# A change to a kernel

A Trainium2 kernel in Tile. Each change is traced through the code before it is run; then its result is given, and at the end why.

## The inputs

From the reference program:

~~~python
D_MODEL = 2048
BATCH = 1
SEQ = 256
DEPTH = 1
DEC_BATCH = 8
DEC_SEQ = 4
PAST_LEN = 2048
PAGE_SIZE = 128
N_META = 16
D_FF = 256 * ((8 * D_MODEL // 3 + 255) // 256)
W_POOL = D_MODEL // 2
W_SSM = D_MODEL // 2
POOL_WINDOWS = (2, 4, 8, 16)
N_POOL_GROUPS = len(POOL_WINDOWS)
POOL_GW = W_POOL // N_POOL_GROUPS
POOL_HIST = max(POOL_WINDOWS) - 1
SSM_GS = 16
N_SSM_GROUPS = W_SSM // SSM_GS
SSM_STATE = 64
W_IN = W_POOL + W_SSM + 2 * D_MODEL
RMS_EPS = 1e-6
kernel_name = "gated_pool_s5_macaron_decoder_step"
~~~

The reference program's inputs, by name, type and shape:

~~~text
x_prompt: float32 [1, 256, 2048]
x_sample: float32 [8, 4, 2048]
state_pool: float32 [1, 8, 15, 1024]
state_ssm_re: float32 [1, 8, 64, 64]
state_ssm_im: float32 [1, 8, 64, 64]
meta_tokens: float32 [16, 2048]
norm_ffn1: float32 [1, 2048]
ffn1_w_gate: float32 [1, 2048, 5632]
ffn1_w_up: float32 [1, 2048, 5632]
ffn1_w_down: float32 [1, 5632, 2048]
norm_mix: float32 [1, 2048]
w_in: float32 [1, 2048, 6144]
b_gate: float32 [1, 4096]
pool_w: float32 [1, 4, 256, 256]
pool_scale: float32 [1, 1024]
ssm_lambda_re: float32 [1, 64, 64]
ssm_lambda_im: float32 [1, 64, 64]
ssm_log_dt: float32 [1, 64]
ssm_b_re: float32 [1, 64, 64, 16]
ssm_b_im: float32 [1, 64, 64, 16]
ssm_c_re: float32 [1, 64, 16, 64]
ssm_c_im: float32 [1, 64, 16, 64]
ssm_d: float32 [1, 1024]
glu_w: float32 [1, 1024, 1024]
glu_b: float32 [1, 1024]
w_branch_a: float32 [1, 1024, 2048]
w_branch_b: float32 [1, 1024, 2048]
w_out: float32 [1, 2048, 2048]
norm_ffn2: float32 [1, 2048]
ffn2_w_gate: float32 [1, 2048, 5632]
ffn2_w_up: float32 [1, 2048, 5632]
ffn2_w_down: float32 [1, 5632, 2048]
final_norm: float32 [2048]
~~~

## The kernel

This version passes the check below. Parts that the changes do not touch are left out, as marked.

~~~python
import math
from contextlib import ExitStack
import concourse.bass as bass
import concourse.tile as tile
from concourse import mybir
from concourse.masks import make_identity
from concourse._compat import with_exitstack
F32 = mybir.dt.float32
F32R = mybir.dt.float32r
I32 = mybir.dt.int32
AF = mybir.ActivationFunctionType
ALU = mybir.AluOpType
PSUM = bass.MemoryType.PSUM
DRAM = bass.MemoryType.DRAM
P = 128
D = 2048
KD = D // P
DFF = 5632
NF = DFF // P
NMETA = 16
NPR = 256
NB = 8
NS = 4
NT = NMETA + NPR + NB * NS
NL = NT - NMETA
S0 = NMETA + NPR
EPS = 1e-6
FC = 4
KC = 4
AHEAD = 2
RAW = 4
SETRATE = 1.0
MIXRATE = 2.2
WP = 1024
KW = WP // P
HIST = 15
WINDOWS = (2, 4, 8, 16)
NJ = 32
JB = 2
NA = S0 // 16
NTV = 16 + NA
PAUSE = 2
BUFS = 6
KUFS = 6
MAGIC = 12582912.0
RSQRT_BITS = 1597463007.0 - 2147483648.0
TOK = [(0, 128), (128, 128), (256, 48)]
VROWS = {"norm_ffn1": (0, 16), "norm_mix": (16, 16), "norm_ffn2": (32, 16), "final_norm": (48, 16),
         "b_gate": (64, 32), "pool_scale": (96, 8), "ssm_d": (104, 8), "glu_b": (112, 8)}
def host_consts():
    import numpy as np
# ... lines 52 to 61 left out
    for b in range(NB):
        s[b, S0 + b * NS] = s[NB + b, S0 + b * NS] = 1.0
    return {"consts": c, "starts": s}
class Ctx:
    pass
def nm(g, s):
    g.uid += 1
    return f"{s}_{g.uid}"
def weight_order():
    def cols(name, c0, kd):
        return [(name, k0, KC, c0) for k0 in range(0, kd, KC)]
    def ffn_order(i):
        out = []
        down = lambda c: [(f"ffn{i}_w_down", c * FC, FC, q * 256) for q in range(8)]
        for p in range(NF // 2):
            out += cols(f"ffn{i}_w_gate", p * 256, KD) + cols(f"ffn{i}_w_up", p * 256, KD)
            if p >= 3 and p % 2 == 1:
                out += down((p - 3) // 2)
        return out + down(NF // FC - 1)
    out = ffn_order(1)
    for p in range(KW // 2):
        out += cols("w_in", WP + p * 256, KD)
    for p in range(KW // 2):
        out += cols("w_in", p * 256, KD)
    out += [("pool_w", 0, 4, 0), ("pool_w", 4, 4, 0)]
    for p in range(KD // 2):
        out += cols("w_in", 2 * WP + p * 256, KD) + cols("w_branch_a", p * 256, KW)
    for p in range(KD // 2):
        out += cols("w_in", 2 * WP + D + p * 256, KD)
    for p in range(KW // 2):
        out += cols("glu_w", p * 256, KW)
    for p in range(KD // 2):
        out += cols("w_branch_b", p * 256, KW)
    for p in range(KD // 2):
        out += cols("w_out", p * 256, KD)
    return out + ffn_order(2)
class Weights:
    def __init__(self, g, pool):
        self.g, self.pool = g, pool
        self.order = weight_order()
        self.raw, self.parts = {}, {}
        self.loaded = self.cut = self.used = 0
    def load(self):
        if self.loaded >= len(self.order):
            return
        g, i = self.g, self.loaded
        name, k0, kk, c0 = self.order[i]
        if name == "pool_w":
            src = g.I[name][0].rearrange("g (k p) c -> p (g k) c", p=P)[:, k0:k0 + kk]
        else:
            src = g.I[name][0][k0 * P:(k0 + kk) * P, c0:c0 + 256].rearrange("(k p) c -> p k c", p=P)
        self.raw[i] = self.pool.tile([P, KC, 256], F32, tag="raw", name=nm(g, "raw"), bufs=RAW)
        g.nc.sync.dma_start(self.raw[i], src)
        self.loaded += 1
    def split(self):
        if self.cut >= len(self.order):
            return
        g, nc, i = self.g, self.g.nc, self.cut
        raw = self.raw.pop(i)
        hi = self.pool.tile([P, KC, 256], F32R, tag="whi", name=nm(g, "whi"), bufs=AHEAD + 1)
        nc.scalar.copy(hi, raw)
        lo = self.pool.tile([P, KC, 256], F32R, tag="wlo", name=nm(g, "wlo"), bufs=AHEAD + 1)
        nc.vector.tensor_tensor(lo, raw, hi.bitcast(F32), ALU.subtract)
        self.parts[i] = hi, lo
        self.cut += 1
    def take(self, *key):
        i = self.used
        assert self.order[i] == key, (self.order[i], key)
        while self.cut < min(i + 1 + AHEAD, len(self.order)):
            if self.loaded <= self.cut:
                self.load()
            self.split()
        while self.loaded < min(self.cut + RAW, len(self.order)):
            self.load()
        self.used += 1
        return self.parts.pop(i)
def setup(ctx, tc, I):
    g = Ctx()
    nc = tc.nc
    g.tc, g.nc, g.I = tc, nc, I
    g.uid = 0
    g.side, g.rate, g.owed, g.post, g.paused = None, 0, 0.0, [], False
    g.dram = ctx.enter_context(tc.tile_pool(name="dram", bufs=1, space=DRAM))
    g.const = ctx.enter_context(tc.tile_pool(name="const", bufs=1))
    g.w = Weights(g, ctx.enter_context(tc.tile_pool(name="wpool", bufs=2)))
    g.act = ctx.enter_context(tc.tile_pool(name="act", bufs=1))
    g.parts = {"X": (g.act, 2 * KD)}
    g.psum = ctx.enter_context(tc.tile_pool(name="psum", bufs=5, space=PSUM))
    g.psaux = ctx.enter_context(tc.tile_pool(name="psaux", bufs=3, space=PSUM))
    g.ident = g.const.tile([P, P], F32, name="ident")
    make_identity(nc, g.ident)
    g.ones = g.const.tile([P, P], F32, name="ones")
    nc.vector.memset(g.ones, 1.0)
    g.vec = g.const.tile([P, 120], F32, name="vec")
    g.hc = g.const.tile([P, NT + NTV + 2], F32, name="hc")
    g.isc = g.dram.tile([32, JB, NT], F32R, name="isc")
    return g
def load_vectors(g, pool):
    nc, I = g.nc, g.I
    vr = pool.tile([P, P], F32, name="vr")
    for name, (r0, n) in VROWS.items():
        src = I[name] if name == "final_norm" else I[name][0]
        nc.scalar.dma_start(vr[r0:r0 + n], src.rearrange("(k p) -> k p", p=P))
    ps = bank(g, "vt", aux=True)
    nc.tensor.transpose(ps[:, :120], vr[:120], g.ident[:120, :120])
    nc.vector.tensor_copy(g.vec, ps[:, :120])
    nc.gpsimd.dma_start(g.hc, I["consts"])
def vcol(g, name, i):
    c = VROWS[name][0] + i
    return g.vec[:, c:c + 1]
def step(g):
    post, g.post = g.post, []
    for f in post:
        f()
    g.owed += g.rate
    while g.owed >= 1.0:
        g.owed -= 1.0
        got = next(g.side, None) if g.side is not None else None
        if got is None:
            g.side = None
        if got == PAUSE:
            g.rate, g.owed, g.paused = 0, 0.0, True
def flush(g):
    post, g.post = g.post, []
    for f in post:
        f()
def drain(g):
    while g.side is not None:
        if next(g.side, None) is None:
            g.side = None
def mm3(g, ps, wh, wl, x, start, stop):
    mm = g.nc.tensor.matmul
    mm(ps, wh, x[0], start=start, stop=False)
    mm(ps, wh, x[1], start=False, stop=False)
    mm(ps, wl, x[0], start=False, stop=stop)
def bank(g, name, aux=False):
    return (g.psaux if aux else g.psum).tile([P, 512], F32, tag="ps", name=nm(g, name))
def part(g, which, n):
    pool, bufs = g.parts[which]
    return pool.tile([P, NT], F32R, tag=which, name=nm(g, which), bufs=bufs)[:, :n]
def split(g, src, n, which, scale=None):
    nc = g.nc
    hi, lo = part(g, which, n), part(g, which, n)
    if scale is None:
        nc.scalar.copy(hi, src)
        nc.vector.tensor_tensor(lo, src, hi.bitcast(F32), ALU.subtract)
    else:
        nc.scalar.activation(hi, src, AF.Copy, scale=scale)
        nc.vector.scalar_tensor_tensor(lo, src, scale, hi.bitcast(F32), ALU.mult, ALU.subtract)
    return hi, lo
class Norm:
    def __init__(self, g, gain, n, which):
        self.g, self.gain, self.n, self.which = g, gain, n, which
        self.x = []
        self.acc = None
        self.r = None
    def add(self, m, xt, add=None):
        self.x.append(split(self.g, xt, self.n, self.which, vcol(self.g, self.gain, m)))
        self.square(m, xt, add)
    def square(self, m, xt, add=None):
        g, n, nc = self.g, self.n, self.g.nc
        if m == 0:
            self.acc = g.act.tile([P, NT], F32, tag="acc", name=nm(g, "acc"))[:, :n]
            nc.scalar.activation(self.acc, xt, AF.Square)
        else:
            sq = g.act.tile([P, NT], F32, tag="sq", name=nm(g, "sq"), bufs=2)[:, :n]
            nc.scalar.activation(sq, xt, AF.Square)
            (add or nc.vector.tensor_tensor)(self.acc, self.acc, sq, ALU.add)
    def toks(self):
        return [(0, P), (P, P), (self.n - P, P)]
    def inverse(self):
        g, nc = self.g, self.g.nc
        ps = bank(g, "ss", aux=True)
        for i, (t0, tn) in enumerate(self.toks()):
            nc.tensor.matmul(ps[:, 2 * i:2 * i + 2], self.acc[:, t0:t0 + tn], g.ones[:, :2], start=True, stop=True)
        y = g.act.tile([P, 3], F32, tag="rt", name=nm(g, "rt"))
        rsqrt(g, y, ps[:, 0:6:2], [P, 3])
        dg = g.act.tile([P, 3, P], F32, tag="dg", name=nm(g, "dg"))
        nc.vector.tensor_tensor(dg, g.ident.unsqueeze(1).to_broadcast([P, 3, P]),
                                y.unsqueeze(2).to_broadcast([P, 3, P]), ALU.mult)
        pr = bank(g, "rb", aux=True)
        for i, (t0, tn) in enumerate(self.toks()):
            nc.tensor.matmul(pr[:, t0:t0 + tn], g.ones, dg[:, i], start=True, stop=True)
        return pr[:, :self.n]
    def finish(self):
        self.r = self.g.act.tile([P, NT], F32, tag="rs_y", name=nm(self.g, "rs_y"), bufs=1)[:, :self.n]
        self.g.nc.vector.tensor_copy(self.r, self.inverse())
    def scaled(self, xts, pool):
        g, n, nc = self.g, self.n, self.g.nc
        pr = self.inverse()
        for m, xt in enumerate(xts):
            xn = pool.tile([P, NT], F32, tag="gs", name=nm(g, "xn"), bufs=2)[:, :n]
            nc.vector.scalar_tensor_tensor(xn, xt, vcol(g, self.gain, m), pr, ALU.mult, ALU.mult)
            self.x.append(split(g, xn, n, self.which))
def rsqrt(g, y, src, shape):
    V = g.nc.vector
    v, t = (g.act.tile(shape, F32, tag=f"rv{i}", name=nm(g, "rv")) for i in range(2))
    q = g.act.tile(shape, I32, tag="rq", name=nm(g, "rq"))
    V.tensor_scalar(v, src, 1.0 / D, EPS, ALU.mult, ALU.add)
    V.tensor_scalar(q, v.bitcast(I32), -0.5, RSQRT_BITS, ALU.mult, ALU.add)
    V.tensor_scalar(v, v, 0.5, None, ALU.mult)
    cur = q.bitcast(F32)
    for _ in range(3):
        V.tensor_tensor(t, cur, cur, ALU.mult)
        V.tensor_tensor(t, t, v, ALU.mult)
        V.scalar_tensor_tensor(y, t, 1.5, cur, ALU.subtract, ALU.mult)
        cur = y
def load_x(g, tp, norm):
    nc, I = g.nc, g.I
    xp = I["x_prompt"][0]
    xs = I["x_sample"].rearrange("b s d -> (b s) d")
    Q = KC * P
    tks = []
    def fetch(c):
        cs = slice(c * Q, (c + 1) * Q)
        tk = [tp.tile([P, Q], F32, tag=f"tok{i}", name=nm(g, "tok"), bufs=2) for i in range(3)]
        nc.sync.dma_start(tk[0][0:NMETA], I["meta_tokens"][:, cs])
        nc.sync.dma_start(tk[0][NMETA:P], xp[0:P - NMETA, cs])
        nc.sync.dma_start(tk[1], xp[P - NMETA:2 * P - NMETA, cs])
        nc.sync.dma_start(tk[2][0:NMETA], xp[2 * P - NMETA:NPR, cs])
        nc.sync.dma_start(tk[2][NMETA:48], xs[:, cs])
        tks.append(tk)
    def turn(c):
        for f in range(KC):
            m = c * KC + f
            ps = bank(g, "tx", aux=True)
            for i, (t0, tn) in enumerate(TOK):
                nc.tensor.transpose(ps[:, t0:t0 + tn], tks[c][i][:tn, f * P:(f + 1) * P], g.ident[:tn, :tn])
            norm.add(m, ps[:, :NT], nc.gpsimd.tensor_tensor)
            nc.vector.tensor_copy(g.x[m], ps[:, :NT])
    return fetch, turn
def proj(g, name, c0, xs, n, kd, before=None):
    ps = [bank(g, "pj")[:, :n] for _ in range(2)]
    for k0 in range(0, kd, KC):
        if before is not None:
            before(k0 // KC)
        wh, wl = g.w.take(name, k0, KC, c0)
        for kk in range(KC):
            k = k0 + kk
            for f in range(2):
                fs = slice(f * P, (f + 1) * P)
                mm3(g, ps[f], wh[:, kk, fs], wl[:, kk, fs], xs[k], k == 0, k == kd - 1)
        step(g)
    return ps
def ffn(g, pool, norm, i, hpart, done, before=None):
    nc, n = g.nc, norm.n
    h = []
    nchunk = NF // FC
    def gate_up(p):
        gs = []
        pg = proj(g, f"ffn{i}_w_gate", p * 256, norm.x, n, KD, before if p == 0 else None)
        def gated():
            if norm.r is None:
                norm.finish()
            for ps in pg:
                t = pool.tile([P, NT], F32, tag="gs", name=nm(g, "gs"), bufs=2)[:, :n]
                nc.vector.tensor_tensor(t, ps, norm.r, ALU.mult)
                nc.scalar.activation(t, t, AF.Silu)
                gs.append(t)
        g.post.append(gated)
        pu = proj(g, f"ffn{i}_w_up", p * 256, norm.x, n, KD)
        def upped():
            for f, ps in enumerate(pu):
                us = pool.tile([P, NT], F32, tag="us", name=nm(g, "us"), bufs=2)[:, :n]
                nc.vector.tensor_tensor(us, ps, norm.r, ALU.mult)
                nc.vector.tensor_tensor(us, us, gs[f], ALU.mult)
                h.append(split(g, us, n, hpart))
        g.post.append(upped)
    def added(m, ps):
        xm = g.x[m][:, NT - n:]
        nc.vector.scalar_tensor_tensor(xm, ps, 0.5, xm, ALU.mult, ALU.add)
    def down(c):
        for q in range(8):
            wh, wl = g.w.take(f"ffn{i}_w_down", c * FC, FC, q * 256)
            for dd in range(2):
                ds_ = slice(dd * P, (dd + 1) * P)
# ... lines 338 to 340 left out
                def out(m=q * 2 + dd, ps=ps):
                    added(m, ps)
                    if c == nchunk - 1:
                        done(m)
                if dd == 0:
                    first = out
            step(g)
            g.post += [first, out]
    for p in range(NF // 2):
        gate_up(p)
        if p >= 3 and p % 2 == 1:
            down((p - 3) // 2)
    down(nchunk - 1)
def dexp(g, pool, dst, src):
    nc = g.nc
    shape = [P, NJ]
    a, n, q, rd = (pool.tile(shape, F32, tag=f"ex{i}", name=nm(g, "ex")) for i in range(4))
    ni = pool.tile(shape, I32, tag="exi", name=nm(g, "exi"))
    nc.vector.tensor_scalar(a, src, -100.0, 89.0, ALU.max, ALU.min)
    nc.vector.tensor_scalar(n, a, 1.4426950408889634, MAGIC, ALU.mult, ALU.add)
    nc.vector.tensor_scalar(n, n, MAGIC, -127.0, ALU.subtract, ALU.max)
    nc.vector.scalar_tensor_tensor(rd, n, -0.693359375, a, ALU.mult, ALU.add)
    nc.vector.scalar_tensor_tensor(rd, n, 2.12194440e-4, rd, ALU.mult, ALU.add)
# ... lines 364 to 370 left out
def ssm_setup(g):
    nc, I, tc = g.nc, g.I, g.tc
    V = nc.vector
    tt, ts_, stt = V.tensor_tensor, V.tensor_scalar, V.scalar_tensor_tensor
    C = g.const
    g.rdec = C.tile([P, NJ], F32, name="rdec")
    g.clhs = [C.tile([P, NJ, 32], F32, name=f"clhs{i}") for i in range(3)]
    g.esc = [g.dram.tile([P, 3, JB, NT], F32, name=f"esc{b}") for b in range(NJ // JB)]
    g.bsc = [g.dram.tile([P, 3 * JB, P], F32R, name=f"bsc{b}") for b in range(NJ // JB)]
    tv = g.hc[:, NT:NT + NTV]
    with ExitStack() as cs_:
        sp = cs_.enter_context(tc.tile_pool(name="ssmset", bufs=1))
        T = lambda name, shape, **k: sp.tile(shape, F32, name=nm(g, name), tag=name, **k)
# ... lines 384 to 390 left out
        ps = bank(g, "pt", aux=True)
# ... lines 392 to 400 left out
        ts_(f, th, 1.0 / (2 * math.pi), MAGIC, ALU.mult, ALU.add)
        ts_(f, f, MAGIC, None, ALU.subtract)
        for c in (-6.28125, -1.934051513671875e-3, -1.2556659146019e-06):
            stt(th, f, c, th, ALU.mult, ALU.add)
        ts_(f, th, 1.0 / (2 * math.pi), None, ALU.mult)
        ts_(fh, f, 1.5 * 2.0 ** 11, 1.5 * 2.0 ** 11, ALU.add, ALU.subtract)
        tt(f, f, fh, ALU.subtract)
        lbr, lbi, cr, ci, dn, t0 = (T(f"l{i}", [P, NJ]) for i in range(6))
        nr = T("nr", [P, NJ])
        yield 1
        c1 = ExitStack()
        sp = c1.enter_context(tc.tile_pool(name="ssmtab", bufs=1))
        T = lambda name, shape, **k: sp.tile(shape, F32, name=nm(g, name), tag=name, **k)
        Tr, Ti = T("Tr", [P, NJ, NTV]), T("Ti", [P, NJ, NTV])
        HJ = NJ // 2
        for hf in range(2):
# ... lines 417 to 420 left out
            tt(u, fh[:, js].unsqueeze(2).to_broadcast(sh), tvb, ALU.mult)
            ts_(v, u, MAGIC, MAGIC, ALU.add, ALU.subtract)
            tt(u, u, v, ALU.subtract)
            tt(v, f[:, js].unsqueeze(2).to_broadcast(sh), tvb, ALU.mult)
            tt(u, u, v, ALU.add)
            yield 1
            ts_(n4, u, 4.0, MAGIC, ALU.mult, ALU.add)
            ts_(n4, n4, MAGIC, None, ALU.subtract)
            stt(u, n4, -0.25, u, ALU.mult, ALU.add)
            ts_(u, u, 2 * math.pi, None, ALU.mult)
# ... lines 431 to 442 left out
            a_, b_ = y2, v
            stt(b_, n4, -1.0, n4, ALU.mult, ALU.min)
            ts_(a_, b_, 1.0, None, ALU.add)
            stt(b_, b_, 2.0, n4, ALU.add, ALU.mult)
            tr, ti = Tr[:, js], Ti[:, js]
            tt(tr, c_, a_, ALU.mult)
            tt(n4, u, b_, ALU.mult)
            tt(tr, tr, n4, ALU.subtract)
            yield 1
            tt(ti, u, a_, ALU.mult)
# ... lines 453 to 456 left out
        for b in range(NJ // JB):
# ... lines 458 to 460 left out
            er, es, ed = ee[:, 0], ee[:, 1], ee[:, 2]
            for e, x0, y0, x1, y1, op in ((er, Tr, Tr, Ti, Ti, ALU.subtract), (e0, Tr, Ti, Ti, Tr, ALU.add)):
                for jj in range(JB):
                    j = b * JB + jj
                    lo3 = lambda t: t[:, j, 0:16].unsqueeze(1).to_broadcast(s3)
                    hi3 = lambda t: t[:, j, 16:NTV].unsqueeze(2).to_broadcast(s3)
                    f3 = lambda t: t[:, jj, :S0].rearrange("p (a b) -> p a b", b=16)
                    tt(f3(e), hi3(x0), lo3(y0), ALU.mult)
                    tt(f3(t2), hi3(x1), lo3(y1), ALU.mult)
                    yield 1
                tt(e[:, :, :S0], e[:, :, :S0], t2[:, :, :S0], op)
                yield 1
            tt(es[:, :, :S0], er[:, :, :S0], e0[:, :, :S0], ALU.add)
            yield 1
            tt(ed[:, :, :S0], er[:, :, :S0], e0[:, :, :S0], ALU.subtract)
            for k in range(3):
                for jj in range(JB):
                    nc.scalar.copy(ee[:, k, jj, S0:].rearrange("p (b s) -> p b s", s=NS),
                                   ee[:, k, jj, 0:NS].unsqueeze(1).to_broadcast([P, NB, NS]))
            nc.gpsimd.dma_start(g.esc[b], ee)
            yield 1
        tt(lbr, g.rdec, Tr[:, :, 1], ALU.mult)
        tt(lbi, g.rdec, Ti[:, :, 1], ALU.mult)
        tt(dn, lr, lr, ALU.mult)
        tt(t0, li, li, ALU.mult)
        tt(dn, dn, t0, ALU.add)
        V.reciprocal(dn, dn)
        ts_(nr, lbr, 1.0, None, ALU.subtract)
        tt(cr, nr, lr, ALU.mult)
        tt(t0, lbi, li, ALU.mult)
# ... lines 491 to 493 left out
        tt(t0, nr, li, ALU.mult)
        tt(ci, ci, t0, ALU.subtract)
        tt(ci, ci, dn, ALU.mult)
        c1.close()
        sp = cs_.enter_context(tc.tile_pool(name="ssmmat", bufs=1))
        T = lambda name, shape, **k: sp.tile(shape, F32, name=nm(g, name), tag=name, **k)
        h0 = [T(f"h0{i}", [P, NB, NJ]) for i in range(2)]
        for i, name in enumerate(("state_ssm_re", "state_ssm_im")):
            src = I[name][0].rearrange("b (j a) p -> (b j) (a p)", a=2)
            hrs = []
            for q in range(2):
                hr = T("hr", [P, P], bufs=4)
                nc.gpsimd.dma_start(hr, src[q * P:(q + 1) * P])
                hrs.append(hr)
            yield 1
            yield 1
            ps = bank(g, "h0", aux=True)
            for q, hr in enumerate(hrs):
                nc.tensor.transpose(ps[:, q * P:(q + 1) * P], hr, g.ident)
            V.tensor_copy(h0[i].rearrange("p b j -> p (b j)"), ps[:, :256])
# ... lines 514 to 517 left out
        tt(t8, h0[1], bc(lbi), ALU.mult)
        tt(ah[0], ah[0], t8, ALU.subtract)
        yield 1
        tt(ah[1], h0[1], bc(lbr), ALU.mult)
# ... lines 522 to 525 left out
        SB = [P, NJ, 16]
        bb = [T(f"bb{i}", SB) for i in range(2)]
        for i, name in enumerate(("ssm_b_re", "ssm_b_im")):
            nc.gpsimd.dma_start(bb[i], I[name][0].rearrange("(j a) p c -> (a p) j c", a=2))
        bc = lambda t: t.unsqueeze(2).to_broadcast(SB)
# ... lines 531 to 533 left out
        tt(m2, bb[1], bc(ci), ALU.mult)
        tt(bx[0], m1, m2, ALU.subtract)
        yield 1
        tt(m1, bb[0], bc(ci), ALU.mult)
# ... lines 538 to 542 left out
        cs = [T(f"cs{i}", [P, 8, 64]) for i in range(3)]
        for i, name in enumerate(("ssm_c_im", "ssm_c_re")):
            nc.gpsimd.dma_start(cs[2 - i], I[name][0].rearrange("(i g) c p -> (g c) i p", i=8))
        tt(cs[0], cs[1], cs[2], ALU.subtract)
        yield 1
        cx = [T(f"cx{i}", [P, 8, 2, 64]) for i in range(3)]
# ... lines 549 to 552 left out
        G = 4
        bds = {}
        def spread(h, i):
            if i == 0:
                bds[h] = T("bd", [P, G, 3, P], bufs=2)
                nc.gpsimd.memset(bds[h], 0.0)
            hj = slice(h * G, (h + 1) * G)
            bv = bds[h][:, :, i, :96].rearrange("p j (r a c) -> p j r a c", r=3, a=2)
            for a in range(2):
                for r in range(3):
                    nc.scalar.copy(bv[a * 64:(a + 1) * 64, :, r, a], bx[i][a * 64:(a + 1) * 64, hj])
            for r in range(2):
                nc.scalar.copy(bds[h][:, :, i, 96 + r * NB:96 + (r + 1) * NB], ah[i][:, :, hj].rearrange("p b j -> p j b"))
        def turned(h, q, jj, bl):
            ps = bank(g, "bt", aux=True)
            for i in range(3):
                nc.tensor.transpose(ps[:, i * P:(i + 1) * P], bds[h][:, q * JB + jj, i], g.ident)
            b3 = bl[:, jj * 3:jj * 3 + 3].rearrange("p i s -> p (i s)")
            nc.scalar.copy(b3, ps[:, :3 * P])
            tt(b3[64:96 + NB], ps[64:96 + NB, :3 * P], b3[64:96 + NB].bitcast(F32), ALU.subtract)
        for h in range(NJ // G + 1):
            if h < NJ // G:
# ... lines 575 to 577 left out
            if h >= 1:
                for q in range(G // JB):
                    bl = sp.tile([P, 3 * JB, P], F32R, name=nm(g, "bl"), tag="bl", bufs=2)
# ... lines 581 to 586 left out
        indr = sp.tile([32, JB, NT], F32R, name="indr")
# ... lines 588 to 599 left out
class Scan:
    def __init__(self, g, sp, usc, stk):
        self.g, self.sp, self.usc, self.up = g, sp, usc, stk
        self.st = g.mix.tile([P, 2, NB + 1, NJ], F32, name="states")
        self.stk = [sp.tile([P, JB, NT], F32R, name=f"stk{i}") for i in range(2)]
        for t in self.stk:
            g.nc.gpsimd.dma_start(t[96:], g.isc)
        self.sparts = []
        self.yps = {}
    def tile(self, name, bufs):
        return self.sp.tile([P, JB, NT], F32, tag=name, name=nm(self.g, name), bufs=bufs)
    def load(self, sb):
        g, sp, nc = self.g, self.sp, self.g.nc
        i, half = divmod(sb, 4 // JB)
        ee = sp.tile([P, 3, JB, NT], F32, tag="ee", name=nm(g, "ee"), bufs=2)
        bl = sp.tile([P, 3 * JB, P], F32R, tag="bl", name=nm(g, "bl"), bufs=1)
        nc.gpsimd.dma_start(self.stk[sb % 2][:96], self.up[i][half * JB:(half + 1) * JB].rearrange("j r t -> r j t"))
        nc.gpsimd.dma_start(bl, g.bsc[sb])
        nc.gpsimd.dma_start(ee, g.esc[sb])
        if half == 0:
            self.u = sp.tile([P, NL], F32, tag="u", name=nm(g, "u"), bufs=2)
            nc.gpsimd.dma_start(self.u, self.usc[i])
        return dict(ee=ee, bl=bl, bu={}, u=self.u)
    def into(self, sb, s, k):
        ri, jj = ((2, 0), (2, 1), (1, 0), (1, 1), (0, 0), (0, 1))[k]
        if jj == 0:
            s["bu"][ri] = self.tile("bu", BUFS)
        ps = bank(self.g, "bu", aux=True)[:, :NT]
        self.g.nc.tensor.matmul(ps, s["bl"][:, jj * 3 + ri], self.stk[sb % 2][:, jj], start=True, stop=True)
        self.g.nc.scalar.copy(s["bu"][ri][:, jj], ps)
    def outof(self, sb, s):
        g = self.g
        i, half = divmod(sb, 4 // JB)
        if half == 0:
            self.yps[i] = bank(g, "yps", aux=True)[:, :NL]
        for jj in range(JB):
            o = (half * JB + jj) * 32
            for k, h in enumerate((2, 1, 0)):
                g.nc.tensor.matmul(self.yps[i][o:o + 32], g.clhs[h][:, sb * JB + jj], s["k"][h][:, jj, NMETA:],
                                   start=k == 0, stop=k == 2)
    def act(self, i, u):
        g, nc = self.g, self.g.nc
        y = g.act.tile([P, NT], F32, tag="acc", name=nm(g, "gy"))[:, :NL]
        w = g.act.tile([P, NT], F32, tag="rs_y", name=nm(g, "gw"))[:, :NL]
# ... lines 644 to 647 left out
        nc.scalar.activation(w, w, AF.Sigmoid, scale=2.0 * 0.044715 * math.sqrt(2.0 / math.pi))
# ... lines 649 to 652 left out
    def rows(self, sb, s):
        g, nc = self.g, self.g.nc
        tt = nc.vector.tensor_tensor
        scan = lambda o, f, x: nc.vector.tensor_tensor_scan(fl(o), fl(f), fl(x), 0.0, ALU.mult, ALU.add)
        fl = lambda x: x.rearrange("p j t -> p (j t)")
        L = lambda x: x[:, :, NMETA:]
# ... lines 659 to 661 left out
        d0 = self.tile("d0", 1)
# ... lines 663 to 665 left out
        k1, k3, k2 = (self.tile("kk", KUFS) for _ in range(3))
# ... lines 667 to 669 left out
        def states():
            for ri, h in enumerate((k2, k3)):
                tt(self.st[:, ri, :, js].rearrange("p k j -> p j k"), k1[:, :, S0 - 1::NS], h[:, :, S0 - 1::NS],
                   ALU.subtract)
# ... lines 674 to 713 left out
    def store(self, O, sp):
        g, nc = self.g, self.g.nc
        for ri in range(2):
            src = self.st[:, ri].rearrange("p k j -> p (k j)")
            sm = O[6 + ri][0].rearrange("b (j a) p -> (b j) (a p)", a=2)
            pm = O[4 + ri][0, 0].rearrange("(j a) p -> j (a p)", a=2)
            for c0, cn, dst in ((0, NJ, pm), (NJ, P, sm[0:P]), (NJ + P, P, sm[P:2 * P])):
                ps = bank(g, "so", aux=True)
                nc.tensor.transpose(ps[:cn, :P], src[:, c0:c0 + cn], g.ident)
                so = sp.tile([P, P], F32, tag="so", name=nm(g, "so"), bufs=2)
                nc.scalar.copy(so[:cn], ps[:cn, :P])
                nc.gpsimd.dma_start(dst, so[:cn])
                yield 1
class Pool:
    def __init__(self, g, O):
        self.g, self.O = g, O
        pool, bufs = g.parts["Y"]
        T = lambda: pool.tile([P, NT], F32, tag="Y", name=nm(g, "pt"), bufs=bufs)
        self.u, self.d = T(), T()
        self.s = [T(), T()]
        LE = HIST + NS
        cut = lambda t, k: t[:, k * NB * LE:(k + 1) * NB * LE].rearrange("p (b t) -> p b t", t=LE)
        t1, t2 = T(), T()
        self.e, self.f = cut(t1, 0), [cut(t1, 1), cut(t2, 0)]
        self.LE = LE
        self.hist = {}
    def fetch(self, i):
        g = self.g
        h = g.mix.tile([NB * HIST, P], F32, tag="hist", name=nm(g, "hist"), bufs=2)
        g.nc.gpsimd.dma_start(h, g.I["state_pool"][0].rearrange("b t w -> (b t) w")[:, i * P:(i + 1) * P])
        self.hist[i] = h
    def tile(self, i, ps):
        g, nc, O = self.g, self.g.nc, self.O
        tt, stt = nc.vector.tensor_tensor, nc.vector.scalar_tensor_tensor
        w = WINDOWS[i // 2]
        u, d, LE = self.u, self.d[:, :NL], self.LE
        th = bank(g, "ph", aux=True)
        nc.tensor.transpose(th[:, :NB * HIST], self.hist.pop(i), g.ident[:NB * HIST, :NB * HIST])
        nc.scalar.copy(u, ps)
        e = self.e
        nc.scalar.copy(e[:, :, :HIST], th[:, :NB * HIST].rearrange("p (b t) -> p b t", t=HIST))
        nc.scalar.copy(e[:, :, HIST:], ps[:, S0:].rearrange("p (b s) -> p b s", s=NS))
        s, es, k, a = u, e, 1, 0
        while k < w:
            s2, e2 = self.s[a], self.f[a]
            tt(s2[:, 2 * k - 1:S0], s[:, 2 * k - 1:S0], s[:, k - 1:S0 - k], ALU.add)
            tt(e2[:, :, 2 * k - 1:], es[:, :, 2 * k - 1:], es[:, :, k - 1:LE - k], ALU.add)
            s, es, k, a = s2, e2, 2 * k, a ^ 1
        stt(d[:, :NPR], s[:, NMETA:S0], 1.0 / w, u[:, NMETA:S0], ALU.mult, ALU.subtract)
        stt(d[:, NPR:].rearrange("p (b s) -> p b s", s=NS), es[:, :, HIST:], 1.0 / w, e[:, :, HIST:],
            ALU.mult, ALU.subtract)
        tp = bank(g, "po", aux=True)
        nt = NT - (S0 - HIST)
        nc.tensor.transpose(tp[:nt, :P], u[:, S0 - HIST:], g.ident)
        up = g.mix.tile([nt, P], F32, tag="up", name=nm(g, "up"), bufs=2)
        nc.scalar.copy(up, tp[:nt, :P])
        cs = slice(i * P, (i + 1) * P)
        nc.gpsimd.dma_start(O[2][0, 0, :, cs], up[:HIST])
        nc.gpsimd.dma_start(O[3][0, :, HIST - NS:, cs], up[HIST:])
        return split(g, d, NL, "Y")
def mixer(g, norm, O):
    nc = g.nc
    live = [(a[:, NMETA:], b[:, NMETA:]) for a, b in norm.x]
    msc = [g.dram.tile([P, NL], F32, name=f"msc{m}") for m in range(KD)]
    gsc = [g.dram.tile([P, NL], F32, name=f"gsc{m}") for m in range(KD)]
    usc, stks, merged = [], [], []
    Z = lambda: g.act.tile([P, NT], F32, tag="sq", name=nm(g, "z"), bufs=2)[:, :NL]
    def u_in(i, ps):
        u = Z_(i)
        nc.scalar.copy(u, ps[:, NMETA:])
        hi = g.act.tile([P, NT], F32R, tag="acc", name=nm(g, "uh"))
        lo = g.act.tile([P, NT], F32R, tag="rs_y", name=nm(g, "ul"))
        nc.scalar.copy(hi, ps)
        nc.vector.tensor_tensor(lo, ps, hi.bitcast(F32), ALU.subtract)
        uk = g.dram.tile([P, NL], F32, name=nm(g, "usc"))
        nc.sync.dma_start(uk, u)
        stk = g.dram.tile([4, 96, NT], F32R, name=nm(g, "stk"))
        for k, x in enumerate((hi, lo, hi)):
            nc.gpsimd.dma_start(stk[:, k * 32:(k + 1) * 32], x)
        usc.append(uk)
        stks.append(stk)
    Z_ = lambda i: Z()
    def gate(ps, c):
        z = Z()
        nc.scalar.activation(z, ps, AF.Sigmoid, bias=vcol(g, "b_gate", c))
        return z
    with ExitStack() as cm:
        g.mix = cm.enter_context(g.tc.tile_pool(name="mix", bufs=1))
        with ExitStack() as cs:
            sp = cs.enter_context(g.tc.tile_pool(name="scan", bufs=1))
            scan = Scan(g, sp, usc, stks)
            pool = Pool(g, O)
            for p in range(KW // 2):
                ps = proj(g, "w_in", WP + p * 256, norm.x, NT, KD)
                g.post += [lambda i=2 * p + f, q=ps[f]: u_in(i, q) for f in range(2)]
                if p == 0:
                    g.side, g.rate = scan.run(), MIXRATE
                    g.owed = -2 * MIXRATE
            dparts, aparts = [], []
            for p in range(KW // 2):
                for f in range(2):
                    pool.fetch(2 * p + f)
                ps = proj(g, "w_in", p * 256, norm.x, NT, KD)
                g.post += [lambda i=2 * p + f, q=ps[f]: dparts.append(pool.tile(i, q)) for f in range(2)]
            flush(g)
            nc.gpsimd.dma_start(O[3][0, :, :HIST - NS], g.I["state_pool"][0, :, NS:])
            for q in range(4):
                if q % 2 == 0:
                    wh, wl = g.w.take("pool_w", 2 * q, 4, 0)
                for f in range(2):
                    ps = bank(g, "pw")[:, :NL]
                    for k in range(2):
                        fs = slice(f * P, (f + 1) * P)
                        kk = 2 * (q % 2) + k
                        mm3(g, ps, wh[:, kk, fs], wl[:, kk, fs], dparts[2 * q + k], k == 0, k == 1)
                    g.post.append(lambda i=2 * q + f, ps=ps: aparts.append(
                        split(g, ps, NL, "Y", vcol(g, "pool_scale", i))))
                    if f == 1:
                        step(g)
            for p in range(KD // 2):
                pg = proj(g, "w_in", 2 * WP + p * 256, live, NL, KD)
                z = []
                g.post.append(lambda: z.extend(gate(pg[f], 2 * p + f) for f in range(2)))
                pa = proj(g, "w_branch_a", p * 256, aparts, NL, KW)
                def gated(p=p, z=z, pa=pa):
                    for f in range(2):
                        nc.vector.tensor_tensor(z[f], pa[f], z[f], ALU.mult)
                        nc.sync.dma_start(msc[2 * p + f], z[f])
                g.post.append(gated)
            for p in range(KD // 2):
                pg = proj(g, "w_in", 2 * WP + D + p * 256, live, NL, KD)
                def gated(p=p, pg=pg):
                    for f in range(2):
                        nc.sync.dma_start(gsc[2 * p + f], gate(pg[f], KD + 2 * p + f))
                g.post.append(gated)
            flush(g)
            drain(g)
        g.side, g.rate = scan.store(O, g.mix), 0.5
        s2 = []
        for p in range(KW // 2):
            ps = proj(g, "glu_w", p * 256, scan.sparts, NL, KW)
            def glu(p=p, ps=ps):
                for f in range(2):
                    m = 2 * p + f
                    z, y = Z(), g.mix.tile([P, NL], F32, tag="ma", name=nm(g, "y"), bufs=3)
                    hi, lo = scan.sparts[m]
                    nc.scalar.activation(z, ps[f], AF.Sigmoid, bias=vcol(g, "glu_b", m))
                    nc.vector.tensor_tensor(y, hi.bitcast(F32), lo.bitcast(F32), ALU.add)
                    nc.vector.tensor_tensor(y, y, z, ALU.mult)
                    s2.append(split(g, y, NL, "Y"))
            g.post.append(glu)
        for p in range(KD // 2):
            T = lambda name: g.mix.tile([P, NL], F32, tag=name, name=nm(g, name), bufs=3)
            zm = []
            for f in range(2):
                z, ma = T("zb"), T("ma")
                nc.gpsimd.dma_start(z, gsc[2 * p + f])
                nc.gpsimd.dma_start(ma, msc[2 * p + f])
                zm.append((z, ma))
            ps = proj(g, "w_branch_b", p * 256, s2, NL, KW)
            def merge(ps=ps, zm=zm):
                for f, (z, ma) in enumerate(zm):
                    nc.vector.tensor_tensor(z, ps[f], z, ALU.mult)
                    nc.vector.tensor_tensor(z, z, ma, ALU.add)
                    merged.append(split(g, z, NL, "X"))
            g.post.append(merge)
        return merged, cm.pop_all()
def final(g, ctx, O):
    nc = g.nc
    yp = ctx.enter_context(g.tc.tile_pool(name="yout", bufs=1))
    toks = ((0, P), (P, P), (2 * P, NB * NS))
    ys = [yp.tile([tn, D], F32, name=f"y{i}") for i, (t0, tn) in enumerate(toks)]
    norm = Norm(g, "final_norm", NL, "Y")
    held = []
    def done(m):
        xm = g.x[m][:, NMETA:]
        norm.square(m, xm)
        xg = yp.tile([P, NL], F32, tag="xg", name=nm(g, "xg"), bufs=4)
        nc.scalar.activation(xg, xm, AF.Copy, scale=vcol(g, "final_norm", m))
        held.append(xg)
        if m % 4 == 3:
            four = list(held)
            held.clear()
            def turn():
                for i, (t0, tn) in enumerate(toks):
                    ps = bank(g, "ty", aux=True)
                    for q in range(4):
                        nc.tensor.transpose(ps[:tn, q * P:(q + 1) * P], four[q][:, t0:t0 + tn], g.ident)
                    eng = nc.scalar.copy if i == 0 else nc.vector.tensor_copy
                    eng(ys[i][:, (m - 3) * P:(m + 1) * P], ps[:tn])
            g.post.append(turn)
    def close():
        ss = yp.tile([P, 3], F32, name="ssq")
        nc.vector.memset(ss, 1.0)
        ps = bank(g, "ssq", aux=True)
        for i, (t0, tn) in enumerate(toks):
            nc.tensor.matmul(ps[:tn, 2 * i:2 * i + 2], norm.acc[:, t0:t0 + tn], g.ones[:, :2], start=True, stop=True)
            nc.vector.tensor_copy(ss[:tn, i:i + 1], ps[:tn, 2 * i:2 * i + 1])
        r = yp.tile([P, 3], F32, name="fr")
        rsqrt(g, r, ss, [P, 3])
        dst = (O[0][0, 0:P], O[0][0, P:2 * P], O[1].rearrange("b s d -> (b s) d"))
        for i, (t0, tn) in enumerate(toks):
            for q in range(2):
                y = ys[i][:, q * 1024:(q + 1) * 1024]
                if q == 0:
                    nc.vector.tensor_scalar(y, y, r[:tn, i:i + 1], None, ALU.mult)
                else:
                    nc.scalar.activation(y, y, AF.Copy, scale=r[:tn, i:i + 1])
                nc.sync.dma_start(dst[i][:, q * 1024:(q + 1) * 1024], y)
    return done, close
def body(ctx, tc, I, O):
    ctx.enter_context(tc.manual_schedule())
    g = setup(ctx, tc, I)
    nc = g.nc
    n1 = Norm(g, "norm_ffn1", NT, "X")
    n2 = Norm(g, "norm_mix", NT, "X")
    xsc = [g.dram.tile([P, NL], F32, name=f"xsc{m}") for m in range(KD)]
    with ExitStack() as c1:
        xpool = c1.enter_context(tc.tile_pool(name="xp1", bufs=1))
        fpool = c1.enter_context(tc.tile_pool(name="ffn1", bufs=1))
        g.parts["H"] = (fpool, 4 * FC)
        g.x = [xpool.tile([P, NT], F32, tag="x", name=f"x{m}", bufs=KD) for m in range(KD)]
        ct = ExitStack()
        tp = ct.enter_context(tc.tile_pool(name="tok", bufs=1))
        load_vectors(g, tp)
        fetch, turn = load_x(g, tp, n1)
        fetch(0)
        g.w.load()
        fetch(1)
        turn(0)
        g.w.load()
        def before(c):
            if c == 0:
                g.w.split()
            if c + 2 < 4:
                fetch(c + 2)
            if c + 1 < 4:
                turn(c + 1)
            if c == 3:
                ct.close()
                g.side, g.rate = ssm_setup(g), SETRATE
        def done(m):
            n2.square(m, g.x[m])
            nc.gpsimd.dma_start(xsc[m], g.x[m][:, NMETA:])
        ffn(g, fpool, n1, 1, "H", done, before)
        flush(g)
        g.rate = 0
        while not g.paused and next(g.side) != PAUSE:
            pass
        n2.scaled(g.x, fpool)
        drain(g)
    ypool = ctx.enter_context(tc.tile_pool(name="acty", bufs=1))
    g.parts["Y"] = (ypool, 2 * KD)
    merged, cm = mixer(g, n2, O)
    with ExitStack() as c2:
        c2.enter_context(cm)
        xpool = c2.enter_context(tc.tile_pool(name="xp2", bufs=1))
        fpool = c2.enter_context(tc.tile_pool(name="ffn2", bufs=1))
        n3 = Norm(g, "norm_ffn2", NL, "Y")
        g.x = [xpool.tile([P, NT], F32, tag="x", name=f"xx{m}", bufs=KD) for m in range(KD)]
        for m in range(KD):
            nc.gpsimd.dma_start(g.x[m][:, NMETA:], xsc[m])
        for p in range(KD // 2):
            ps = proj(g, "w_out", p * 256, merged, NL, KD)
            def out(p=p, ps=ps):
                for f in range(2):
                    xm = g.x[2 * p + f][:, NMETA:]
                    nc.vector.tensor_tensor(xm, ps[f], xm, ALU.add)
                    n3.add(2 * p + f, xm)
            g.post.append(out)
        done, close = final(g, c2, O)
        ffn(g, fpool, n3, 2, "X", done)
        flush(g)
        flush(g)
        close()
INS = ["x_prompt", "x_sample", "state_pool", "state_ssm_re", "state_ssm_im", "meta_tokens",
       "norm_ffn1", "ffn1_w_gate", "ffn1_w_up", "ffn1_w_down", "norm_mix", "w_in", "b_gate", "pool_w",
       "pool_scale", "ssm_lambda_re", "ssm_lambda_im", "ssm_log_dt", "ssm_b_re", "ssm_b_im", "ssm_c_re",
       "ssm_c_im", "ssm_d", "glu_w", "glu_b", "w_branch_a", "w_branch_b", "w_out", "norm_ffn2",
       "ffn2_w_gate", "ffn2_w_up", "ffn2_w_down", "final_norm"]
OUTS = [(1, NPR, D), (NB, NS, D), (1, 1, HIST, WP), (1, NB, HIST, WP),
        (1, 1, 64, 64), (1, 1, 64, 64), (1, NB, 64, 64), (1, NB, 64, 64)]
def kernel(**inputs):
# ... lines 997 to 1002 left out
    I = {n: nc.dram_tensor(f"in_{n}", a.shape, mybir.dt.from_np(a.dtype), kind="ExternalInput").ap()
         for n, a in arrays.items()}
    O = [nc.dram_tensor(f"out_{i}", s, F32, kind="ExternalOutput").ap() for i, s in enumerate(OUTS)]
    with tile.TileContext(nc) as tc, ExitStack() as ctx:
        body(ctx, tc, I, O)
    r = run_bass_kernel_spmd(nc, [{f"in_{n}": a for n, a in arrays.items()}], core_ids=[0])
    return tuple(r.results[0][f"out_{i}"] for i in range(len(OUTS)))
~~~

## The check

Each version is built for the chip and then run in the instruction-level simulator with its race detector on. The run must end, and the outputs must be finite and agree with the reference within bounds. A version can fail by a data race, a semaphore race, a deadlock, NaN or inf, wrong values, a read of memory that it has not written, or a refusal by the build. The simulator fills memory that was never written with NaN and refuses most reads of bytes that still belong to an earlier tile. Tile gives a tile its slot at its first write; tiles of one tag take their slots in the order in which the code first writes them, while other ready work may be reordered; a deadlock over slots is found when the kernel is built.

## Change 1, to the kernel above

~~~diff
--- before.py
+++ after.py
@@ -27,7 +27,7 @@
 EPS = 1e-6
 FC = 4
 KC = 4
-AHEAD = 2
+AHEAD = 1
 RAW = 4
 SETRATE = 1.0
 MIXRATE = 2.2
@@ -100,7 +100,7 @@
         self.g, self.pool = g, pool
         self.order = weight_order()
         self.raw, self.parts = {}, {}
-        self.loaded = self.cut = self.used = 0
+        self.loaded = self.nhi = self.nlo = self.used = 0
     def load(self):
         if self.loaded >= len(self.order):
             return
@@ -113,26 +113,24 @@
         self.raw[i] = self.pool.tile([P, KC, 256], F32, tag="raw", name=nm(g, "raw"), bufs=RAW)
         g.nc.sync.dma_start(self.raw[i], src)
         self.loaded += 1
-    def split(self):
-        if self.cut >= len(self.order):
-            return
-        g, nc, i = self.g, self.g.nc, self.cut
-        raw = self.raw.pop(i)
-        hi = self.pool.tile([P, KC, 256], F32R, tag="whi", name=nm(g, "whi"), bufs=AHEAD + 1)
-        nc.scalar.copy(hi, raw)
-        lo = self.pool.tile([P, KC, 256], F32R, tag="wlo", name=nm(g, "wlo"), bufs=AHEAD + 1)
-        nc.vector.tensor_tensor(lo, raw, hi.bitcast(F32), ALU.subtract)
-        self.parts[i] = hi, lo
-        self.cut += 1
+    def high(self):
+        i = self.nhi
+        if i < len(self.order):
+            hi = self.pool.tile([P, KC, 256], F32R, tag="whi", name=nm(self.g, "whi"), bufs=AHEAD + 2)
+            self.g.nc.scalar.copy(hi, self.raw[i])
+            self.parts[i] = hi
+            self.nhi += 1
+    def low(self):
+        i = self.nlo
+        if i < len(self.order):
+            raw, hi = self.raw.pop(i), self.parts[i]
+            lo = self.pool.tile([P, KC, 256], F32R, tag="wlo", name=nm(self.g, "wlo"), bufs=AHEAD + 2)
+            self.g.nc.vector.tensor_tensor(lo, raw, hi.bitcast(F32), ALU.subtract)
+            self.parts[i] = hi, lo
+            self.nlo += 1
     def take(self, *key):
         i = self.used
-        assert self.order[i] == key, (self.order[i], key)
-        while self.cut < min(i + 1 + AHEAD, len(self.order)):
-            if self.loaded <= self.cut:
-                self.load()
-            self.split()
-        while self.loaded < min(self.cut + RAW, len(self.order)):
-            self.load()
+        assert self.order[i] == key and self.nlo > i, (self.order[i], key)
         self.used += 1
         return self.parts.pop(i)
 def setup(ctx, tc, I):
@@ -170,9 +168,10 @@
     c = VROWS[name][0] + i
     return g.vec[:, c:c + 1]
 def step(g):
-    post, g.post = g.post, []
-    for f in post:
-        f()
+    g.w.high()
+    flush(g)
+    g.w.low()
+    g.w.load()
     g.owed += g.rate
     while g.owed >= 1.0:
         g.owed -= 1.0
@@ -209,6 +208,14 @@
         nc.scalar.activation(hi, src, AF.Copy, scale=scale)
         nc.vector.scalar_tensor_tensor(lo, src, scale, hi.bitcast(F32), ALU.mult, ALU.subtract)
     return hi, lo
+def splits(g, srcs, n, which):
+    nc = g.nc
+    out = [(part(g, which, n), part(g, which, n)) for _ in srcs]
+    for (hi, lo), src in zip(out, srcs):
+        nc.scalar.copy(hi, src)
+    for (hi, lo), src in zip(out, srcs):
+        nc.vector.tensor_tensor(lo, src, hi.bitcast(F32), ALU.subtract)
+    return out
 class Norm:
     def __init__(self, g, gain, n, which):
         self.g, self.gain, self.n, self.which = g, gain, n, which
@@ -321,11 +328,12 @@
         g.post.append(gated)
         pu = proj(g, f"ffn{i}_w_up", p * 256, norm.x, n, KD)
         def upped():
-            for f, ps in enumerate(pu):
-                us = pool.tile([P, NT], F32, tag="us", name=nm(g, "us"), bufs=2)[:, :n]
-                nc.vector.tensor_tensor(us, ps, norm.r, ALU.mult)
-                nc.vector.tensor_tensor(us, us, gs[f], ALU.mult)
-                h.append(split(g, us, n, hpart))
+            us = [pool.tile([P, NT], F32, tag="us", name=nm(g, "us"), bufs=2)[:, :n] for _ in range(2)]
+            for f in range(2):
+                nc.vector.tensor_tensor(us[f], pu[f], norm.r, ALU.mult)
+            for f in range(2):
+                nc.vector.tensor_tensor(us[f], us[f], gs[f], ALU.mult)
+            h.extend(splits(g, us, n, hpart))
         g.post.append(upped)
     def added(m, ps):
         xm = g.x[m][:, NT - n:]
@@ -473,12 +481,12 @@
             tt(es[:, :, :S0], er[:, :, :S0], e0[:, :, :S0], ALU.add)
             yield 1
             tt(ed[:, :, :S0], er[:, :, :S0], e0[:, :, :S0], ALU.subtract)
+            yield 1
             for k in range(3):
                 for jj in range(JB):
                     nc.scalar.copy(ee[:, k, jj, S0:].rearrange("p (b s) -> p b s", s=NS),
                                    ee[:, k, jj, 0:NS].unsqueeze(1).to_broadcast([P, NB, NS]))
             nc.gpsimd.dma_start(g.esc[b], ee)
-            yield 1
         tt(lbr, g.rdec, Tr[:, :, 1], ALU.mult)
         tt(lbi, g.rdec, Ti[:, :, 1], ALU.mult)
         tt(dn, lr, lr, ALU.mult)
@@ -828,8 +836,8 @@
                         mm3(g, ps, wh[:, kk, fs], wl[:, kk, fs], dparts[2 * q + k], k == 0, k == 1)
                     g.post.append(lambda i=2 * q + f, ps=ps: aparts.append(
                         split(g, ps, NL, "Y", vcol(g, "pool_scale", i))))
-                    if f == 1:
-                        step(g)
+                if q % 2:
+                    step(g)
             for p in range(KD // 2):
                 pg = proj(g, "w_in", 2 * WP + p * 256, live, NL, KD)
                 z = []
@@ -848,22 +856,24 @@
                 g.post.append(gated)
             flush(g)
             drain(g)
-        g.side, g.rate = scan.store(O, g.mix), 0.5
+        mixb = cm.enter_context(g.tc.tile_pool(name="mixb", bufs=1))
+        g.side, g.rate = scan.store(O, mixb), 0.5
         s2 = []
         for p in range(KW // 2):
             ps = proj(g, "glu_w", p * 256, scan.sparts, NL, KW)
             def glu(p=p, ps=ps):
+                z, y = [Z() for _ in range(2)], [mixb.tile([P, NL], F32, tag="y", name=nm(g, "y"), bufs=2) for _ in range(2)]
                 for f in range(2):
                     m = 2 * p + f
-                    z, y = Z(), g.mix.tile([P, NL], F32, tag="ma", name=nm(g, "y"), bufs=3)
                     hi, lo = scan.sparts[m]
-                    nc.scalar.activation(z, ps[f], AF.Sigmoid, bias=vcol(g, "glu_b", m))
-                    nc.vector.tensor_tensor(y, hi.bitcast(F32), lo.bitcast(F32), ALU.add)
-                    nc.vector.tensor_tensor(y, y, z, ALU.mult)
-                    s2.append(split(g, y, NL, "Y"))
+                    nc.scalar.activation(z[f], ps[f], AF.Sigmoid, bias=vcol(g, "glu_b", m))
+                    nc.vector.tensor_tensor(y[f], hi.bitcast(F32), lo.bitcast(F32), ALU.add)
+                for f in range(2):
+                    nc.vector.tensor_tensor(y[f], y[f], z[f], ALU.mult)
+                s2.extend(splits(g, y, NL, "Y"))
             g.post.append(glu)
         for p in range(KD // 2):
-            T = lambda name: g.mix.tile([P, NL], F32, tag=name, name=nm(g, name), bufs=3)
+            T = lambda name: mixb.tile([P, NL], F32, tag=name, name=nm(g, name), bufs=4)
             zm = []
             for f in range(2):
                 z, ma = T("zb"), T("ma")
@@ -875,7 +885,7 @@
                 for f, (z, ma) in enumerate(zm):
                     nc.vector.tensor_tensor(z, ps[f], z, ALU.mult)
                     nc.vector.tensor_tensor(z, z, ma, ALU.add)
-                    merged.append(split(g, z, NL, "X"))
+                merged.extend(splits(g, [z for z, _ in zm], NL, "X"))
             g.post.append(merge)
         return merged, cm.pop_all()
 def final(g, ctx, O):
@@ -941,12 +951,17 @@
         g.w.load()
         fetch(1)
         turn(0)
+        g.w.high()
+        g.w.low()
         g.w.load()
         def before(c):
             if c == 0:
-                g.w.split()
-            if c + 2 < 4:
-                fetch(c + 2)
+                fetch(2)
+                g.w.load()
+                fetch(3)
+                g.w.load()
+                g.w.high()
+                g.w.low()
             if c + 1 < 4:
                 turn(c + 1)
             if c == 3:
~~~

### Trace

**Step 1. The diff, hunk by hunk.**
- `AHEAD` 2→1. `cut` becomes `nhi`, `nlo`.
- `Weights.split` becomes `high` (scalar, tag whi) and `low` (vector, tag wlo), each with `bufs=AHEAD + 2` = 3. `take` only asserts and pops.
- `step`: high, flush, low, load, then the side generator.
- New `splits`, which writes two hi tiles and then two lo tiles.
- `upped` batched: us 2 slots, tag H or X.
- `ssm_setup`: one yield moved ahead of the copies.
- `pool_w` loop: steps at q=1 and q=3 only, so psum tag ps holds four banks.
- New pool `mixb` (y 2, zb 4, ma 4, so 2). `glu` and `merge` batched.
- `body`: high/low(0) early. `before(0)` does fetch(2), load, fetch(3), load, high, low.

**Step 2. Weight counters.** In `body`: load 0, high 0, low 0, load 1. `before(0)`: load 2, load 3, high 1, low 1. So at take(0) loaded=4, nhi=nlo=2. First step: high 2, low 2, load 4. After k steps nlo=k+2 and loaded=k+4. Take k needs nlo>k, which is k+2>k. High in the next step reads `self.raw[k+2]`, and k+2<k+4. At the end, `if i < len(self.order)` and the guard in `load` stop each counter. The assert cannot fire provided each take has one step.

**Step 3. Is there one step per take?** `proj` has one take and one `step(g)` per k0. `down` has one per q. `pool_w` takes at q=0 and q=2 and steps under `if q % 2:`, at 1 and 3: two and two. The old code had four steps there, which would now advance nlo beyond the three slots; the changed condition keeps the count equal.

**Step 4. Slots of whi, wlo and raw.** At the step following take k, high and low make part k+2. With three slots it reuses part k-1, whose matmuls were issued before take k. Part k and part k+1 keep theirs. Load k+4 reuses the raw slot of k, last read by `low` of k, issued earlier. For k=0: raw 4 over raw 0, read by low(0) in `body`. Scalar waits for old matmuls, vector for scalar, sync for vector; no wait points forward.

**Step 5. Does fetch(3) block for ever?** tok tags have `bufs=2`. fetch(2) reuses fetch(0), read by turn(0), issued. fetch(3) reuses fetch(1), whose reader turn(1) is written later in `before(0)`. The sync queue then holds at fetch(3), with load 3 behind it. What does turn(1) need? fetch(1), ident, vec, psaux banks; its scalar and vector work stands behind high(1) and low(1), which need raw 1, loaded before fetch(2). None of this needs fetch(3) or raw 3. Can the builder take a slot whose releasing reader is written later? The earlier version holds such a case: zb with bufs=3 loads z0, z1, z2, z3, and z3 needs the slot of z0, read only in `merge(0)`, which is flushed inside the following `proj`. There too a DMA queue waited for a reader written later, and that version built. The mechanism matches, and the cross-engine order above has no cycle.

**Step 6. PSUM in pool_w.** `flush(g)` precedes it, so pending pj readers are issued. q=0 and q=1 open four banks of five; step at q=1 runs all four lambdas. q=2 takes the fifth, then reused ones with readers issued. q=3 flushes before the next `proj`. Each group keeps its own bank, so start flags cannot clear a neighbour's bits; the Trainium skill says the clear covers one whole bank over the written quadrants. `dparts` was filled by the flush. aparts are still appended in the order 0..7, before `w_branch_a` reads them.

**Step 7. Tags H, X and Y under `splits`.** First writes are now hi0, hi1, lo0, lo1. H has 16 slots: after upped(3), h0..h7 occupy 16. down(0) frees 8, upped(4) and upped(5) take 8. At down(1) h4..h11 are 16 again. X for merged: 32 tiles, over norm_mix parts last read in the gate projections. Y: aparts 16 plus sparts 16 make 32; s2's 16 come after aparts were read. Postponing aparts by one q also postpones them past more dparts releases. Nothing needs a seventeenth or thirty-third slot.

**Step 8. `upped`, `glu`, `merge` data.** us has two tiles for two slots, both first written in the first loop. gs[f] was filled in `gated`, one proj earlier. In `glu`, z uses both sq slots and y both y slots; each product reads its own z[f], y[f]. `merge` finishes both z before `splits`. Operand types and engines equal those of `split`: at most one PSUM input per vector instruction. Values are the same.

**Step 9. The moved yield.** After `ed`, the generator yields, then copies ee[..., 0:NS] into the tail and sends it. Posts between do not touch ee. The last block runs on into `lbr` without a yield; those read Tr and rdec, already written. Yield count unchanged.

**Step 10. `mixb` lifetime.** It opens on `cm` after the scan pool has closed, and `cm.pop_all()` carries it into c2, so store and merge tiles remain valid. Store yields six times at rate 0.5 and ends in the projections.

**Step 11. Space in the last phase, bytes per partition, padded to 32.** const 512+512+480+1376+128+12288=15296. wpool 16384+12288+12288=40960. act: X 38912, acc 1216, sq 2432, rs_y 1216, dg 1536, small ones 128 = 45440. acty 38912. mix 2304+1024+1024=4352. mixb 2304+4608+4608+1024=12544. xp2 19456. ffn2 4864. yout 24576+4608+64=29248. Sum 211072. The Trainium skill's SBUF page gives 224 minus 16, about 208 KiB = 212992. That leaves about 1,800. Growth is 4608 over the earlier 206464. Hidden lines in `rows` or `act` could add tiles to mix or act; no printed line shows one. During the scan, mix is 7936 smaller, so that phase gains room.

**Step 12. Weighing.** No printed line gives a failure. The riskiest new access is fetch(3) writing the tok slots of fetch(1) ahead of turn(1); the dependence of turn(1) on only earlier sync transfers closes it. Second is the thin space margin, where a refusal is possible only through unseen tiles. Third are the counters, closed by equal takes and steps. The forecast is that the version will pass.

Verdict before the run: it passes the check (chance of passing: 83 in 100).

### Result

The version passed the check.

## Why change 1 passed

A near version deadlocked:

~~~text
DeadlockException: Deadlock detected!
Tile y_2488_15754 (needed by I-15758, InstTensorTensor from kernel.py::869) is waiting for a slot of tag 'ma' of pool 'mix' (bufs=3); all of that tag's slots are held by ma_2479_15716, ma_2481_15720, y_2487_15753.
Tile raw_2512_15858 (needed by I-15859, InstDMACopy from kernel.py::114) is waiting for a slot of tag 'raw' of pool 'wpool' (bufs=4); all of that tag's slots are held by raw_2472_15678, raw_2477_15713, raw_2494_15771, raw_2499_15806.
If the tiles on a line above must be live at the same time, raise bufs= for their tag or give some of them another tag.
  line 1020, in kernel: with tile.TileContext(nc) as tc, ExitStack() as ctx:
~~~

From that version to this one:

~~~diff
--- before.py
+++ after.py
@@ -857,10 +857,11 @@
             flush(g)
             drain(g)
-        g.side, g.rate = scan.store(O, g.mix), 0.5
+        mixb = cm.enter_context(g.tc.tile_pool(name="mixb", bufs=1))
+        g.side, g.rate = scan.store(O, mixb), 0.5
         s2 = []
         for p in range(KW // 2):
             ps = proj(g, "glu_w", p * 256, scan.sparts, NL, KW)
             def glu(p=p, ps=ps):
-                z, y = [Z() for _ in range(2)], [g.mix.tile([P, NL], F32, tag="ma", name=nm(g, "y"), bufs=3) for _ in range(2)]
+                z, y = [Z() for _ in range(2)], [mixb.tile([P, NL], F32, tag="y", name=nm(g, "y"), bufs=2) for _ in range(2)]
                 for f in range(2):
                     m = 2 * p + f
@@ -873,5 +874,5 @@
             g.post.append(glu)
         for p in range(KD // 2):
-            T = lambda name: g.mix.tile([P, NL], F32, tag=name, name=nm(g, name), bufs=3)
+            T = lambda name: mixb.tile([P, NL], F32, tag=name, name=nm(g, name), bufs=4)
             zm = []
             for f in range(2):
~~~

The fragile place is the last `glu`. `g.post.append(glu)` for p=3 is flushed only in the first `step(g)` of the first `w_branch_b` projection. By then the p=0 trip of the merge loop has already filled two `ma` tiles, which only `merge(0)` reads, later on the vector queue.

The batched `glu` keeps two y tiles live at once. In the near version they shared tag `ma` (bufs=3), so four tiles wanted three slots. The message shows this: `y_2488` waits while `ma_2479`, `ma_2481` and `y_2487` hold the slots. The vector add that would write `y_2488` stands ahead of the `merge` that frees the two ma tiles. The raw line is likely a consequence, since `low` on the vector engine frees raw slots.

Here `mixb.tile([P, NL], F32, tag="y", ..., bufs=2)` gives y its own two slots, so the pair needs nothing from `ma`. The passing kernel before the change shared `ma` safely: it finished each y before the next, so two ma plus one y fitted three.

`zb` and `ma` at 4 hold the tiles of two trips. Whether 3 would do once y is separate was not run. The rule comes from the message and the code: tiles live together need that many slots of their tag.

On a chip. No chip run of this version is shown, and a pass in the simulator leaves that open.

The trace in hindsight. Step 8 decided it only in passing: "y both y slots" is true, but no step sets the flush of `glu(3)` beside the two `ma` tiles already held. Step 12 ranks fetch(3) as riskiest instead. The sum 211072 and a margin of about 1,800 recount correctly, as do the four old steps against two takes.

Step 7 rests on left-out lines of `act` for the timing of sparts. Its Y count also omits Pool's 6 tiles and the 16 of dparts, so "thirty-third slot" was not shown from print. The pass settles, for the build and simulator, the Y slots, fetch(3) ahead of turn(1), and the space margin.

To carry over. When deferred work is batched so that two tiles of a tag are live together, count the tag's slots at the point where the work is flushed, including tiles that the next phase has already loaded and that a later instruction on the same engine must free.
